# A change to a kernel

A Trainium2 kernel in Tile. Each change is traced through the code before it is run; then its result is given, and at the end why.

## The inputs

From the reference program:

~~~python
D_MODEL = 1024
BATCH = 1
SEQ = 512
DEPTH = 1
N_HEADS = 8
N_KV_HEADS = 2
HEAD_DIM = 64
GQA_GROUP = N_HEADS // N_KV_HEADS
ATTN_DIM = N_HEADS * HEAD_DIM
KV_DIM = N_KV_HEADS * HEAD_DIM
WINDOW = 128
ATTN_BLOCK = 128
ROT_DIM = HEAD_DIM // 4
ROPE_THETA = 500000.0
CONV_DIM = D_MODEL // 2
CONV_WIDTH = 3
SPLIT_SIZES = (ATTN_DIM, KV_DIM, KV_DIM, CONV_DIM, CONV_DIM, CONV_DIM, D_MODEL, D_MODEL)
PROJ_WIDTH = sum(SPLIT_SIZES)
SPLIT_POINTS = tuple(int(v) for v in np.cumsum(SPLIT_SIZES)[:-1])
N_GROUPS = 4
EXPERTS_PER_GROUP = 8
N_EXPERTS = N_GROUPS * EXPERTS_PER_GROUP
TOP_K = 2
D_FF_EXPERT = D_MODEL // 4
MOE_BLOCK = 128
NORM_EPS = 1e-6
MASK_VALUE = -1e30
DEPTH_2 = 2
ROPE_DIM = HEAD_DIM // 4
Q_BLOCK = 128
D_FF = 4 * D_MODEL
A_HEADS = 8
A_NOPE = HEAD_DIM - ROPE_DIM
A_KV_RANK = 256
IDX_HEADS = 8
IDX_DIM = 64
TOPK_MAX = 256
B_HEADS = 8
C_HEADS = 16
C_KV_GROUPS = 2
C_HPG = C_HEADS // C_KV_GROUPS
CMP_LEN = 32
CMP_STRIDE = 16
CMP_HIDDEN = 2 * HEAD_DIM
def setup_inputs(seed=0):
    out = dict(first_inputs(seed))
    for name, value in second_inputs(seed + 1).items():
        if name != "x":
            out[name + "_2"] = value
    return out
def setup_inputs(seed=0):
    import zlib
    import numpy as np
    out = dict(_drawn_inputs(seed))
    spreads = {}
    factors = {'q_norm_g': 6.533,
     'k_norm_g': 6.849,
     'attn_sink': 8.0,
     'b_router_group': 7.468,
     'b_router_expert': 4.617,
     'attn_norm_2': 3.842,
     'a_kv_norm_2': 8.0,
     'a_kidx_norm_2': 6.146,
     'c_b_gate_2': 18.426,
     'c_pe_k_2': 134.875,
     'c_pe_v_2': 188.552,
     'final_norm_2': 22.824,
     'mlp_norm_2': 4.717}
    for name, (base, spread) in spreads.items():
        noise = np.random.default_rng([zlib.crc32(name.encode()), seed]).standard_normal(out[name].shape)
        drawn = base * np.exp(spread * noise) if base else spread * noise
        out[name] = __import__('jax').numpy.asarray(drawn.astype(out[name].dtype))
    for name, factor in factors.items():
        out[name] = (out[name] * factor).astype(out[name].dtype)
    return out
~~~

## The kernel

This version passes the check below. Parts that the changes do not touch are left out, as marked.

~~~python
import math
from collections import deque
from contextlib import ExitStack
import numpy as np
import concourse.bass as bass
import concourse.tile as tile
from concourse import mybir
from concourse._compat import with_exitstack
from concourse.masks import make_identity
F32 = mybir.dt.float32
F32R = mybir.dt.float32r
BF = mybir.dt.bfloat16
I32 = mybir.dt.int32
AF = mybir.ActivationFunctionType
OP = mybir.AluOpType
AX = mybir.AxisListType
T = 512
NT = 4
D = 1024
# ... lines 20 to 22 left out
CAP = 48
M = 64 + CAP
HM = 72
NE = 32
# ... lines 27 to 36 left out
class Weights:
# ... lines 38 to 72 left out
    def split(self):
# ... lines 74 to 91 left out
        for s, eng in zip((slice(0, a), slice(a, shape[-2])), self.engines or (nc.vector, nc.vector)):
            s = (*n, s)
            for d, x, y in sums:
                nc.vector.tensor_tensor(d[s], x[s], y[s], op=OP.subtract)
            nc.scalar.copy(h[s], r[s])
            eng.tensor_tensor(lo[s], r[s], h[s].bitcast(F32), op=OP.subtract)
        k.put(*frees)
# ... lines 99 to 116 left out
    def done(self, hl):
        for t in hl:
            self.k.put(t)
        self.ahead()
class Kern:
    def __init__(self, ctx, tc, I, out, dbg):
        self.ctx, self.tc, self.nc, self.I, self.out = ctx, tc, tc.nc, I, out
# ... lines 124 to 126 left out
        self.big = ep(tc.tile_pool(name="big", bufs=1))
        self.wk = ep(tc.tile_pool(name="wk", bufs=2))
        self.psum = ep(tc.tile_pool(name="psum", bufs=1, space=bass.MemoryType.PSUM))
        self.dram = ep(tc.tile_pool(name="dram", bufs=1, space=bass.MemoryType.DRAM))
# ... lines 131 to 135 left out
    def q(self, shape, dtype, name="q"):
        if not self.freeq:
            raise MemoryError(name + " " + " ".join(sorted(x[1].name for x in self.tag.values())))
        i = self.freeq.popleft()
        if name[0] != "w":
            self.W.reserve = max(0, self.W.reserve - 1)
        t = self.big.tile(shape, dtype, tag=f"q{i}", name=name)
        self.tag[id(t)] = (i, t)
        return t
    def put(self, *ts):
        for t in ts:
            i, _ = self.tag.pop(id(t))
            self.freeq.append(i)
    def bank(self, shape=(128, 512), dtype=F32):
        i = self.freeb.popleft()
        t = self.psum.tile(list(shape), dtype, tag=f"b{i}", name="ps")
        self.tag[id(t)] = (i, t)
        return t
    def free(self, *bs):
        for b in bs:
            i, _ = self.tag.pop(id(b))
            self.freeb.append(i)
    def need(self, n):
        self.W.reserve = n
# ... lines 160 to 166 left out
    def dump(self, name, ap):
# ... lines 168 to 170 left out
        elif name in self.dbg:
            self.nc.sync.dma_start(self.dbg[name], ap)
    def mm3(self, ps, ah, al, bh, bl, first, last):
# ... lines 174 to 176 left out
        mm(ps, al, bh, start=False, stop=last)
# ... lines 178 to 181 left out
    def tm_gen(self, key, xT, nk, n, evac, nu=None):
        banks = [self.bank() for _ in range(NT)]
        nu = nu or len(xT) // nk
        for u in range(nu):
            hl = self.W.take(f"{key}/{u}")
            for t in range(NT):
                for k in range(nk):
                    xh, xl = xT[u * nk + k]
                    s = slice(t * 128, (t + 1) * 128)
                    self.mm3(banks[t][:, :n], xh[:, s], xl[:, s], hl[0][:, k, :n], hl[1][:, k, :n],
# ... lines 192 to 198 left out
            self.W.done(hl)
    def tm_steps(self, key, xT, nk, n, evac, rest):
        for u in range(len(xT) // nk):
            hl = self.W.take(f"{key}/{u}")
            for t in range(NT):
                b = self.bank()
                for k in range(nk):
                    xh, xl = xT[u * nk + k]
                    s = slice(t * 128, (t + 1) * 128)
                    self.mm3(b[:, :n], xh[:, s], xl[:, s], hl[0][:, k, :n], hl[1][:, k, :n], k == 0, k == nk - 1)
# ... lines 209 to 213 left out
            self.W.done(hl)
            for _ in range(rest):
                yield
    def tm_rows(self, key, xT, n, evac, norm):
# ... lines 218 to 220 left out
        for t in range(NT):
            b = self.bank()
# ... lines 223 to 231 left out
        for hl in us:
            self.W.done(hl)
        post(NT - 1, 0)
    def fm(self, keys, xT, nf, evac, pump=0, mix=None):
        n = 0
        for full in self.fm_gen(keys, xT, nf, evac):
# ... lines 238 to 240 left out
            elif mix and n < 6 and full is not None:
                next(mix)
                n += 1
    def fm_gen(self, keys, xT, nf, evac):
# ... lines 245 to 247 left out
        banks = [self.bank() for f in range(n)]
        c = 0
        def part(f, c0, c1):
            hl, s, b = hls[f // nf], slice(f % nf * 128, f % nf * 128 + 128), banks[f]
            for k, (xh, xl) in enumerate(xT):
                self.mm3(b[:, c0:c1], hl[0][:, k, s], hl[1][:, k, s], xh[:, c0:c1], xl[:, c0:c1], k == 0,
# ... lines 254 to 266 left out
    def transposes(self, srcs, rows, evac):
        b = self.bank()
# ... lines 269 to 276 left out
        self.nc.gpsimd.tensor_tensor(dst, src, gB, op=OP.mult)
        self.nc.vector.tensor_scalar(dst, dst, self.norm_scale(src), None, op0=OP.mult)
    def norm_scale(self, src):
        st = self.wk.tile([128, 4], F32, name="nst", bufs=4)
        junk = self.wk.tile([128, D], BF, name="junk", tag="a2", bufs=8)
        self.nc.scalar.activation(junk, src, AF.Square, accum_out=st[:, 0:1])
        self.rsqrt(st[:, 2:3], st[:, 0:1], D, st[:, 1:2], st[:, 3:4])
# ... lines 284 to 289 left out
        for _ in range(3):
# ... lines 291 to 296 left out
    def gain(self, src, queue=None):
        g = self.wk.tile([128, D], F32, name="gB", bufs=1)
        (queue or self.nc.gpsimd).dma_start(g, bc_rows(src, D))
        return g
    def norm_T(self, gB, pool=True):
# ... lines 302 to 304 left out
        def step(t):
            xn = self.wk.tile([128, D], F32, name="xn", tag="a4", bufs=3)
            self.norm_rows(self.xr(t), gB, xn, pool)
            self.split_T(t, xn, hs, ls)
        return [(hs[k // 4][:, k % 4, :], ls[k // 4][:, k % 4, :]) for k in range(8)], step
    def norm_halves(self, gB, use):
        nc, wk, D2 = self.nc, self.wk, D // 2
        held = {}
        def square(x, dst):
            junk = wk.tile([128, D], BF, name="junk", tag="a2", bufs=8)
            nc.scalar.activation(junk[:, 0:D2], x, AF.Square, accum_out=dst)
        def pre(t, h):
            s = slice(h * D2, (h + 1) * D2)
            xn = wk.tile([128, D], F32, name="xn", tag="a4", bufs=3)
            st = wk.tile([128, 4], F32, name="nst", bufs=4)
            held[t] = xn, st
            square(self.xr(t)[:, s], st[:, 0:1])
            nc.vector.tensor_scalar(st[:, 1:2], st[:, 0:1], -0.5 / D, -0.5 * EPS, op0=OP.mult, op1=OP.add)
            nc.vector.tensor_tensor(xn[:, s], self.xr(t)[:, s], gB[:, s], op=OP.mult)
        def post(t, h):
            s, o = slice(h * D2, (h + 1) * D2), slice((1 - h) * D2, (2 - h) * D2)
            xn, st = held.pop(t)
            v, x = nc.vector, self.xr(t)
            p, b, a, r = [st[:, i:i + 1] for i in range(4)]
            square(x[:, o], p)
            v.scalar_tensor_tensor(a, p, -0.5 / D, b, op0=OP.mult, op1=OP.add)
# ... lines 331 to 344 left out
    def split_T(self, t, src, hs, ls):
        nc = self.nc
        for half in range(len(hs)):
            b = self.bank()
# ... lines 349 to 353 left out
            nc.scalar.copy(hs[half][:, :, s], bv)
            nc.vector.tensor_tensor(ls[half][:, :, s], bv, hs[half][:, :, s].bitcast(F32), op=OP.subtract)
            self.free(b)
    def xr(self, t):
        return self.x[t // 2][:, t % 2]
    def get_x(self, src, queue=None):
        self.x = [self.q([128, 2, D], F32, "x") for _ in range(2)]
        for t in range(NT):
            (queue or self.nc.scalar).dma_start(self.xr(t), src[t * 128:(t + 1) * 128])
    def park_x(self):
        for t in range(NT):
            self.nc.scalar.dma_start(self.xd[t * 128:(t + 1) * 128], self.xr(t))
        self.put(*self.x)
    def park_row(self, t):
        self.nc.scalar.dma_start(self.xd[t * 128:(t + 1) * 128], self.xr(t))
    def add_x(self, n):
        def evac(t, b):
            xs = self.xr(t)[:, n * 512:(n + 1) * 512]
            self.nc.vector.tensor_tensor(xs, b, xs, op=OP.add)
        return evac
    def rope(self, v, nh, tiles=range(NT)):
# ... lines 375 to 386 left out
    def head_norm(self, v, n, nh, gB, scale=None):
        nc = self.nc
        st = self.wk.tile([128, 4, NT * nh], F32, name="hst", bufs=1)
        for t in range(NT):
            sq = self.wk.tile([128, nh * n], F32, name="hsq", tag="a2", bufs=8)
# ... lines 392 to 401 left out
    def prep_q(self, v, heads, q1):
        nc = self.nc
        for i, h in enumerate(heads):
            src = self.wk.tile([128, NT, 128], F32, name="qsrc", tag="a2", bufs=8)
            x = v[:, :, h, :]
            nc.vector.tensor_copy(src[:, :, 0:64].bitcast(F32R), x)
            nc.vector.tensor_tensor(src[:, :, 64:128], x, src[:, :, 0:64], op=OP.subtract)
            def evac(b):
                nc.scalar.copy(q1[:, i, :], b)
            self.transposes([src[:, t, :] for t in range(NT)], 128, evac)
    def prep_k(self, v, heads, k1, k2):
        nc = self.nc
        for i, h in enumerate(heads):
            src = self.wk.tile([128, NT, 2, 64], F32, name="qsrc", tag="a2", bufs=8)
            lo = self.wk.tile([128, NT, 2, 64], F32, name="ksrc", tag="a2", bufs=8)
            x = v[:, :, h, None, :].to_broadcast([128, NT, 2, 64])
            nc.vector.tensor_copy(src.bitcast(F32R), x)
            nc.vector.tensor_tensor(lo, x, src, op=OP.subtract)
            self.transposes([flat(src[:, t]) for t in range(NT)], 128,
                            lambda b: nc.scalar.copy(k1[:, i, :], b))
# ... lines 422 to 424 left out
        for k, _ in enumerate(self.attending(items)):
# ... lines 426 to 430 left out
    def attending(self, items, depth=4):
        nc, wk = self.nc, self.wk
# ... lines 433 to 449 left out
        def scores(s, g):
# ... lines 451 to 454 left out
            b = S[s, g] = self.bank()
# ... lines 456 to 475 left out
        def exps(s, g):
            a, i = items[s]
            if g == 0:
                P[s] = wk.tile([128, 1280], F32, name="P", tag="a4", bufs=3)
# ... lines 480 to 501 left out
        def turn(s, g):
            a, i = items[s]
            b, c = self.bank(), 0
# ... lines 505 to 520 left out
        def high(s, g):
            b, ph, pl, _ = PT[s, g]
            if items[s][0].w == 1:
                (nc.vector.tensor_copy if (3 * s + g) % items[s][0].dve == 1 else nc.scalar.copy)(ph, b[:, :ph.shape[1]])
                self.free(b)
                return
            nc.scalar.copy(ph, b[:, :ph.shape[1]])
        def low(s, g):
# ... lines 529 to 531 left out
            nc.vector.tensor_tensor(pl, b[:, :ph.shape[1]], ph.bitcast(F32), op=OP.subtract)
            self.free(b)
        O = []
        def values(s, g):
# ... lines 536 to 539 left out
            if g == 0 and a.opens:
                O.append(self.bank())
# ... lines 542 to 568 left out
        for ring in rings.values():
            self.put(*ring)
    def to_T(self, dh, dl, off=0):
        nc = self.nc
        def fin(i, b, halves):
            r, p = slice(i % 2 * 64, i % 2 * 64 + 64), off + i // 2
            x, engine = b[r], nc.vector
            if halves:
                x, engine = self.wk.tile([128, T], F32, name="osum", tag="a2", bufs=8)[r], nc.gpsimd
                nc.scalar.copy(x, b[64:128])
                nc.vector.tensor_tensor(x, b[0:64], x, op=OP.add)
            nc.scalar.copy(dh[r, p], x)
            engine.tensor_tensor(dl[r, p], x, dh[r, p].bitcast(F32), op=OP.subtract)
# ... lines 582 to 623 left out
class Trunk(Kern):
    def plan(self):
        I, W = self.I, self.W
# ... lines 627 to 652 left out
        for e in range(NE + 1):
            if e < NE:
# ... lines 655 to 701 left out
    def consts(self):
        nc, I, c = self.nc, self.I, self.cst
        self.W.reserve = 13
        self.xd = self.dram.tile([T + CAP, D], F32, name="xd")
        self.hd = self.dram.tile([T, D], F32, name="hd")
        self.scr = self.dram.tile([1, 1], I32, name="scr")
        self.get_x(I["x"][0], nc.sync)
# ... lines 709 to 714 left out
        def tri(name, dtype, fill0, fill, sg, base, op=OP.is_ge):
            m = c.tile([128, 128], dtype, name=name)
            nc.vector.memset(m, fill0)
            nc.gpsimd.affine_select(out=m, in_=m, pattern=[[sg, 128]], compare_op=op, fill=fill, base=base,
                                    channel_multiplier=-sg)
# ... lines 720 to 722 left out
        self.before = tri("before", BF, 1.0, 0.0, 1, -1)
# ... lines 724 to 728 left out
    def consts2(self):
        nc, I, c = self.nc, self.I, self.cst
# ... lines 731 to 749 left out
        self.io32 = c.tile([128, 2, NE], F32, name="io32")
        for i, (st, base) in enumerate(((1, 0), (T, -CAP))):
            nc.gpsimd.iota(self.io32[:, i], pattern=[[st, NE]], base=base, channel_multiplier=0,
                           allow_small_or_imprecise_dtypes=True)
        self.io8 = c.tile([128, 8], F32, name="io8")
        nc.gpsimd.iota(self.io8, pattern=[[1, 8]], base=0, channel_multiplier=0,
                       allow_small_or_imprecise_dtypes=True)
        self.io64 = c.tile([128, 2, CAP], F32, name="io64")
        nc.gpsimd.iota(self.io64, pattern=[[0, 2], [1, CAP]], base=0, channel_multiplier=0,
                       allow_small_or_imprecise_dtypes=True)
        self.tok = c.tile([128, NT], F32, name="tok")
        nc.gpsimd.iota(self.tok, pattern=[[128, NT]], base=1, channel_multiplier=1,
                       allow_small_or_imprecise_dtypes=True)
        self.spare = c.tile([128, 1], F32, name="spare")
        nc.gpsimd.iota(self.spare, pattern=[[0, 1]], base=T + 1, channel_multiplier=1,
                       allow_small_or_imprecise_dtypes=True)
        self.even = c.tile([128, 2], F32, name="even")
        for i in range(2):
            nc.vector.memset(self.even[:, i:i + 1], 1.0 - i)
            nc.gpsimd.affine_select(out=self.even[:, i:i + 1], in_=self.even[:, i:i + 1], pattern=[[0, 1]],
                                    compare_op=OP.is_ge, fill=float(i), base=CAP - 1, channel_multiplier=-1)
    def zeros(self):
        nc = self.nc
        z = self.wk.tile([128, D], F32, name="zero", tag="a4", bufs=3)
        nc.vector.memset(z, 0.0)
        nc.gpsimd.dma_start(self.xd[T:], z[0:CAP])
    def mixer1(self):
# ... lines 777 to 780 left out
        self.put(*self.x)
        self.consts2()
        qt = self.q([128, NT, 8, 64], F32, "qt")
        kt_ = self.wk.tile([128, NT, 2, 64], F32, name="k", tag="a2", bufs=8)
        v, vv = self.q([128, NT, 2, 64], F32, "v"), self.q([128, NT, 1, 128], F32R, "vv")
        self.tm("q", xT, 4, 512, lambda t, b: nc.vector.tensor_copy(flat(qt[:, t]), b))
        def kv_evac(t, b):
            nc.vector.tensor_copy(kt_[:, t], b[:, 0:128].rearrange("p (h c) -> p h c", h=2))
            bv = b[:, 128:256].rearrange("p (h c) -> p h c", h=2)
            nc.scalar.copy(v[:, t], bv[:, 0:1].to_broadcast([128, 2, 64]))
            nc.scalar.copy(vv[:, t, :, 0:64], bv[:, 1:2])
            nc.vector.tensor_tensor(vv[:, t, :, 64:128], bv[:, 1:2], vv[:, t, :, 0:64].bitcast(F32), op=OP.subtract)
# ... lines 793 to 813 left out
        cw = self.wk.tile([4, T], F32, name="cwr", tag="a2", bufs=8)
# ... lines 815 to 817 left out
        b = self.bank()
# ... lines 819 to 822 left out
        for u in range(2):
            self.fm(f"cx{u}", xT, 2, lambda f, b: nc.scalar.copy(cx[:, f], b), pump=1)
            self.fm(f"cc{u}", xT, 2, lambda f, b: nc.vector.tensor_mul(up[:, f], b, cx[:, f]), pump=1)
            def cb_evac(f, b):
                g = u * 2 + f
                cv = self.wk.tile([128, T], F32, name="cv", tag="a2", bufs=8)
# ... lines 829 to 834 left out
                nc.scalar.copy(ch[:, g], cv)
                nc.vector.tensor_tensor(cl[:, g], cv, ch[:, g].bitcast(F32), op=OP.subtract)
            self.fm(f"cb{u}", xT, 2, cb_evac, pump=1)
        self.pump(99)
        self.put(cu)
# ... lines 840 to 842 left out
        def prep2():
# ... lines 844 to 847 left out
            self.put(qt)
# ... lines 849 to 861 left out
        self.put(q1, q1b, k12, v, vv)
# ... lines 863 to 869 left out
        b = self.bank()
# ... lines 871 to 880 left out
        self.put(*self.xq)
# ... lines 882 to 886 left out
        for u in range(2):
            def ap_evac(f, b):
                nc.vector.tensor_mul(sg[0][u][:, f], b, sg[0][u][:, f])
            def cp_evac(f, b):
# ... lines 891 to 893 left out
                nc.scalar.copy(mh[u][:, f], s)
                nc.vector.tensor_tensor(ml[u][:, f], s, mh[u][:, f].bitcast(F32), op=OP.subtract)
            self.fm(f"ap{u}", oT, 4, ap_evac)
            self.fm(f"cp{u}", cT, 4, cp_evac)
        self.put(ch, cl, oh, ol)
        for s in sg:
            self.put(*s)
        self.get_x(self.I["x"][0])
        self.W.look, self.W.cuts = 16, 2
        banks = [[self.bank() for _ in range(2)] for _ in range(NT)]
        def part(hl, u, n, t):
            s = slice(t * 128, (t + 1) * 128)
            for k in range(4):
                self.mm3(banks[t][n], mh[u][:, k, s], ml[u][:, k, s], hl[0][:, k], hl[1][:, k], u + k == 0, u * k == 3)
        for n in range(2):
            hl = self.W.take(f"wo{n}/0")
            for t in range(NT):
                part(hl, 0, n, t)
            self.W.done(hl)
        self.put(mh[0], ml[0])
        self.route_begin()
        us = [self.W.take(f"wo{n}/1") for n in range(2)]
        self.W.cuts, self.W.look = 0, 11
        self.W.ahead()
        for t in range(NT):
            for n in range(2):
                part(us[n], 1, n, t)
                self.add_x(n)(t, banks[t][n])
                self.free(banks[t][n])
            if t > 0:
                self.route_step(t - 1)
        self.put(mh[1], ml[1])
        for hl in us:
            self.W.done(hl)
        self.route_step(NT - 1)
        self.dump("x1", self.x)
    def logits(self, x, b):
        nc, wk = self.nc, self.wk
        hT = [wk.tile([128, 4, 128], F32, name="hT", tag="a2", bufs=8) for _ in range(2)]
        for half in range(2):
            bt = self.bank()
            for i in range(4):
                k = half * 4 + i
                nc.tensor.transpose(bt[:, i * 128:(i + 1) * 128], x[:, k * 128:(k + 1) * 128], self.idf)
            (nc.scalar.copy if half else nc.vector.tensor_copy)(flat(hT[half]), bt)
            self.free(bt)
        for k in range(8):
            nc.tensor.matmul(b, hT[k // 4][:, k % 4], self.wr[:, k], start=k == 0, stop=k == 7)
    def route_begin(self):
        c = self.cst
        self.C = c.tile([128, NT, NE], BF, name="C")
        self.pos = c.tile([128, NT, 2], F32, name="pos")
        self.key = c.tile([128, NT, 2], F32, name="key")
        self.gate = c.tile([128, NT, 2], F32, name="gate")
# ... lines 948 to 953 stand in the diff
        with self.tc.high_priority(400):
            self.route_tile(t)
    def route_tile(self, t):
        nc, wk = self.nc, self.wk
        i = t % 2
        if i == 0:
            self.lb = self.bank()
            self.L = wk.tile([128, 2, 36], F32, name="rL", bufs=2)
        x, o = self.xr(t), self.lb[:, i * 36:(i + 1) * 36]
        h = wk.tile([128, D], F32, name="h2", tag="a4", bufs=3)
        hk, xk, gk = h.rearrange("p (k q) -> p q k", k=8), x.rearrange("p (q k) -> p q k", k=8), self.gB2.rearrange(
            "p (q k) -> p q k", k=8)
        nc.vector.tensor_tensor(hk, xk, gk, op=OP.mult)
        self.logits(x, o)
        r = self.norm_scale(x)
        nc.vector.scalar_tensor_tensor(self.L[:, i], o, r, self.br, op0=OP.mult, op1=OP.add)
        nc.scalar.activation(h, h, AF.Copy, scale=r)
        nc.scalar.dma_start(self.hd[t * 128:(t + 1) * 128], h)
        self.park_row(t)
        if i == 1:
            self.free(self.lb)
            self.route(t // 2, self.L)
        if t == NT - 1:
            self.tables()
    def route(self, p, L):
        nc, wk = self.nc, self.wk
        tt, red, stt = nc.vector.tensor_tensor, nc.vector.tensor_reduce, nc.vector.scalar_tensor_tensor
        ps = slice(2 * p, 2 * p + 2)
        s = wk.tile([128, 10, 2], F32, name="rs", bufs=2)
        oh = wk.tile([128, 2, 4], F32, name="rw", bufs=2)
        top = wk.tile([128, 2, 8], F32, name="rt8", bufs=2)
        ix = wk.tile([128, 2, 8], mybir.dt.uint32, name="rix", bufs=2)
        ef = wk.tile([128, 2, 2], F32, name="ref", bufs=2)
        pr = wk.tile([128, 2, 2, NE], F32, name="rv", tag="a1", bufs=3)
        ER = wk.tile([128, 3, 2, 2 * NE], F32, name="rE", tag="a2", bufs=8)
        E, RI, RG = [ER[:, i].rearrange("p t (k e) -> p t k e", k=2) for i in range(3)]
        self.RI[p], self.RG[p] = RI, RG
        def bc(x, n):
            return x[:, :, None].to_broadcast([128, 2, n])
        G = L[:, :, 0:4]
        red(s[:, 0], G, axis=AX.X, op=OP.max)
        tt(oh, G, bc(s[:, 0], 4), op=OP.is_equal)
# ... lines 996 to 1006 left out
        tt(E, ef[:, :, :, None].to_broadcast([128, 2, 2, NE]),
           self.io32[:, 0, None, None, :].to_broadcast([128, 2, 2, NE]), op=OP.is_equal)
        tt(self.C[:, ps], E[:, :, 0], E[:, :, 1], op=OP.add)
        b = self.bank()
        for i in range(2):
            t, o = 2 * p + i, b[:, i * NE:(i + 1) * NE]
# ... lines 1013 to 1015 left out
        tt(RI, E, self.tok[:, ps, None, None].to_broadcast([128, 2, 2, NE]), op=OP.mult)
        pos = self.pos[:, ps]
        bv = b[:, 0:2 * NE].rearrange("p (t e) -> p t e", t=2)
        tt(pr, E, bv[:, :, None, :].to_broadcast([128, 2, 2, NE]), op=OP.mult)
        self.free(b)
        red(pos, pr, axis=AX.X, op=OP.add)
        P1 = self.P1[p] = wk.tile([128, 4, 2 * CAP], F32, name="P1", tag="a2", bufs=8)
        tt(P1, pos.rearrange("p t k -> p (t k)")[:, :, None].to_broadcast([128, 4, 2 * CAP]),
           flat(self.io64)[:, None, :].to_broadcast([128, 4, 2 * CAP]), op=OP.is_equal)
        def rest():
            tt(oh, G, bc(s[:, 0], 4), op=OP.subtract)
            tt(s[:, 2:4].rearrange("p k t -> p t k"), top[:, :, 0:2], top[:, :, 0:1].to_broadcast([128, 2, 2]),
               op=OP.subtract)
            nc.scalar.activation(oh, oh, AF.Exp)
            nc.scalar.activation(s[:, 2:4], s[:, 2:4], AF.Exp)
            red(s[:, 4], oh, axis=AX.X, op=OP.add)
            tt(s[:, 5], s[:, 2], s[:, 3], op=OP.add)
            tt(s[:, 5], s[:, 4], s[:, 5], op=OP.mult)
            nc.vector.reciprocal(s[:, 6], s[:, 5])
            for k in range(2):
                tt(self.gate[:, ps, k], s[:, 2 + k], s[:, 6], op=OP.mult)
            tt(RG, E, self.gate[:, ps, :, None].to_broadcast([128, 2, 2, NE]), op=OP.mult)
            tt(pr, E, self.io32[:, 1, None, None, :].to_broadcast([128, 2, 2, NE]), op=OP.mult)
            red(self.key[:, ps], pr, axis=AX.X, op=OP.add)
            tt(self.key[:, ps], self.key[:, ps], pos, op=OP.add)
        self.rests.append(rest)
    def tables(self):
        nc = self.nc
        def table(R):
            b = self.bank()
            for p in range(2):
                for i in range(4):
                    nc.tensor.matmul(b[0:2 * CAP, 0:NE], self.P1[p][:, i], R[p][:, i // 2, i % 2], start=p == 0 and i == 0,
                                     stop=p == 1 and i == 3)
            return b
        b = table(self.RI)
        x = self.wk.tile([2 * CAP, 2, NE], F32, name="tmp", tag="a1", bufs=3)
        u, v = x[:, 0], x[:, 1]
        stt = nc.vector.scalar_tensor_tensor
        nc.vector.tensor_scalar(u, b[0:2 * CAP, 0:NE], 0.0, self.spare[0:2 * CAP, 0:1], op0=OP.is_equal, op1=OP.mult)
        stt(v, u, -1.0, b[0:2 * CAP, 0:NE], op0=OP.add, op1=OP.add)
# ... lines 1057 to 1062 stand in the diff
        b = table(self.RG)
        nc.scalar.copy(self.gsl, b[0:2 * CAP, 0:NE])
        self.free(b)
    def moe(self):
        nc, c, wk = self.nc, self.cst, self.wk
        self.put(*self.x)
        XT = {}
        self.W.reserve = 5
        self.W.limit = [u[0] for u in self.W.units].index("bv/0")
        self.W.look, self.W.cuts = 16, 0
        self.W.ahead()
        rows = self.q([2 * CAP, 2, D], F32, "xg")
        self.W.reserve = 0
        self.W.look, self.W.cuts = 16, 2
        with self.tc.issue_after(self.routed.ins):
            self.W.ahead()
        self.W.look, self.W.cuts = 17, 2
        def load(p):
            nc.gpsimd.indirect_dma_start(
                out=rows[:, p % 2], out_offset=None, in_=self.hd[:, :], bounds_check=T - 1, oob_is_err=False,
                in_offset=bass.IndirectOffsetOnAxis(ap=self.gidx[:, p:p + 1], axis=0))
        def xt(p):
            xg = rows[:, p % 2]
            for half in range(2):
                b = self.bank()
                for i in range(4):
                    k = half * 4 + i
                    nc.tensor.transpose(b[:, i * 2 * CAP:(i + 1) * 2 * CAP], xg[:, k * 128:(k + 1) * 128],
                                        self.idf[0:2 * CAP, 0:2 * CAP])
                for e in range(2):
                    x = XT[2 * p + e, half] = wk.tile([128, 4, M], F32R, name="xgT", tag="a2", bufs=8)
                    nc.gpsimd.memset(x[:, :, CAP:64].bitcast(F32), 0.0)
                    bv = b[:, 0:8 * CAP].rearrange("p (k e c) -> p k e c", k=4, e=2)[:, :, e]
                    nc.scalar.copy(x[:, :, 0:CAP], bv)
                    nc.vector.tensor_tensor(x[:, :, 64:M], bv, x[:, :, 0:CAP].bitcast(F32), op=OP.subtract)
                self.free(b)
        H = {}
        hid0 = c.tile([128, 256], F32, name="hid")
        nc.gpsimd.memset(hid0, 0.0)
        def mm2(b, x, h, lo, first, last):
            nc.tensor.matmul(b[0:M], x, h, start=first, stop=False)
            nc.tensor.matmul(b[0:M], x, lo, start=False, stop=last)
        def both(dst, b):
            nc.scalar.copy(dst, b[64:M])
            nc.vector.tensor_tensor(dst, b[0:CAP], dst, op=OP.add)
        def up(e):
            self.W.look = max(3, int(17 - 1.2 * e))
            self.W.cuts = 2 if e < 8 else 1
            b = self.bank()
            for i in range(2):
                hl = self.W.take(f"gu{e}/{i}")
                x = XT.pop((e, i))
                for k in range(4):
                    mm2(b.rearrange("p (w f) -> p w f", w=2), x[:, k], hl[0][:, :, k], hl[1][:, :, k], i + k == 0,
                        i + k == 4)
                if i == 0:
                    self.W.done(hl)
                    if e > 0:
                        hidT(e - 1)
            gu = wk.tile([CAP, 512], F32, name="gu", tag="a2", bufs=8)
            hid = hid0
            sl = wk.tile([CAP, 256], F32, name="sl", tag="a1", bufs=3)
            both(gu, b)
            self.free(b)
            nc.scalar.activation(sl, gu[:, 0:256], AF.Silu)
            nc.vector.scalar_tensor_tensor(hid[0:CAP], gu[:, 256:512], self.gsl[0:CAP, e:e + 1], sl, op0=OP.mult,
                                           op1=OP.mult)
            H[e] = hid
            self.W.done(hl)
        def hidT(e):
            b = self.bank()
            hid = H[e]
            for i in range(2):
                nc.tensor.transpose(b[:, i * 128:(i + 1) * 128], hid[:, i * 128:(i + 1) * 128], self.idf)
            bv = b[:, 0:256].rearrange("p (k c) -> p k c", k=2)
            H[e] = hq = wk.tile([128, 2, HM], F32, name="hT", tag="a1", bufs=3)
            nc.scalar.copy(hq, bv[:, :, 0:HM])
            self.free(b)
# ... lines 1141 to 1160 stand in the diff
        load(0)
        load(1)
        mark = nc.sync.dma_start(self.scr, self.gidx[0:1, 0:1])
        with self.tc.issue_after(mark.ins), self.tc.issue_after(self.routed.ins):
            self.W.ahead()
        b = self.bank()
        for t in range(NT):
            nc.tensor.matmul(b[0:1, 0:NE], self.onesb[:, 0:1], self.C[:, t], start=t == 0, stop=t == NT - 1)
        mf = wk.tile([1, 1], F32, name="ovf", bufs=1)
        mi = wk.tile([1, 1], I32, name="ovi", bufs=1)
        nc.vector.tensor_reduce(mf, b[0:1, 0:NE], axis=AX.X, op=OP.max)
        nc.vector.tensor_copy(mi, mf)
        self.free(b)
        self.most = nc.values_load(mi[0:1, 0:1], min_val=0, max_val=T)
        xt(0)
        load(2)
        for e in range(NE):
            up(e)
            if e > 0:
                down(e - 1)
            if e % 2 == 0 and e + 2 < NE:
# ... lines 1182 to 1197 stand in the diff
        nc, wk, tc, I = self.nc, self.wk, self.tc, self.I
        with tc.If(self.most > CAP):
            h2 = [self.q([128, 2, D], F32, "oh2") for _ in range(2)]
            for t in range(NT):
                nc.sync.dma_start(h2[t // 2][:, t % 2], self.hd[t * 128:(t + 1) * 128])
            gu = [self.q([128, 4, T], F32, "ogu") for _ in range(2)]
            dn = self.q([128, 2, D], F32, "odn")
            oh = self.q([128, NT, 3, 128], F32, "ooh")
            xg = self.q([128, 8 + NT, 128], F32, "oxg")
            xgT, gT = xg[:, 0:8], xg[:, 8:8 + NT]
            yq = self.q([128, 2, D], F32, "oy")
            y, hid, sl, hT = yq[:, 0], yq[:, 1, 0:256], yq[:, 1, 256:512], yq[:, 1, 512:768]
            key = wk.tile([128, 2, NT, 2], F32, name="okey", bufs=1)
            io = wk.tile([128, 128], F32, name="oio", tag="a1", bufs=3)
            nc.gpsimd.iota(io, pattern=[[1, 128]], base=0, channel_multiplier=0,
                           allow_small_or_imprecise_dtypes=True)
            nc.vector.tensor_scalar(key[:, 1], self.pos, float(CAP), -1e6, op0=OP.is_lt, op1=OP.mult)
            nc.vector.tensor_tensor(key[:, 0], self.key, key[:, 1], op=OP.add)
            key = key[:, 0]
            with tc.For_i(0, NE, 1) as e:
                for i in range(2):
                    ks = slice(4 * i, 4 * i + 4)
                    for w, c in ((I["w_gate_e"], 0), (I["w_up_e"], 256)):
                        v = w[0, bass.ds(e, 1)].rearrange("o (p k) f -> p (o k) f", p=128)
                        nc.sync.dma_start(gu[i][:, :, c:c + 256], v[:, ks])
                nc.sync.dma_start(dn, I["w_down_e"][0, bass.ds(e, 1)].rearrange("o (k p) f -> p (o k) f", p=128))
                for blk in range(4):
                    for t in range(NT):
                        for k in range(2):
                            nc.vector.tensor_scalar(oh[:, t, k], io, key[:, t, k:k + 1], None, op0=OP.is_equal)
                        nc.vector.tensor_tensor(oh[:, t, 2], oh[:, t, 0], oh[:, t, 1], op=OP.add)
                        for k in range(2):
                            nc.vector.tensor_scalar(oh[:, t, k], oh[:, t, k], self.gate[:, t, k:k + 1], None,
                                                    op0=OP.mult)
                        nc.vector.tensor_tensor(oh[:, t, 0], oh[:, t, 0], oh[:, t, 1], op=OP.add)
                    nc.vector.tensor_scalar(key, key, -128.0, None, op0=OP.add)
                    for half in range(2):
                        b = self.bank()
                        for i in range(4):
                            c = (half * 4 + i) * 128
                            for t in range(NT):
                                nc.tensor.matmul(b[:, i * 128:(i + 1) * 128], h2[t // 2][:, t % 2, c:c + 128],
                                                 oh[:, t, 2], start=t == 0, stop=t == NT - 1)
                        nc.vector.tensor_copy(flat(xgT[:, half * 4:half * 4 + 4]), b)
                        self.free(b)
                    b = self.bank()
                    for k in range(8):
                        nc.tensor.matmul(b, xgT[:, k], gu[k // 4][:, k % 4], start=k == 0, stop=k == 7)
                    nc.scalar.activation(sl, b[:, 0:256], AF.Silu)
                    nc.vector.tensor_mul(hid, b[:, 256:512], sl)
                    self.free(b)
                    b = self.bank()
                    for i in range(2):
                        nc.tensor.transpose(b[:, i * 128:(i + 1) * 128], hid[:, i * 128:(i + 1) * 128], self.idf)
                    nc.vector.tensor_copy(hT, b[:, 0:256])
                    self.free(b)
                    for n in range(2):
                        s = slice(n * 512, (n + 1) * 512)
                        b = self.bank()
                        for k in range(2):
                            nc.tensor.matmul(b, hT[:, k * 128:(k + 1) * 128], dn[:, k, s], start=k == 0, stop=k == 1)
                        nc.vector.tensor_copy(y[:, s], b)
                        self.free(b)
                    self.transposes([oh[:, t, 0] for t in range(NT)], 128,
                                    lambda b: nc.vector.tensor_copy(flat(gT), b))
                    for t in range(NT):
                        z = wk.tile([128, D], F32, name="oz", tag="a4", bufs=3)
                        for n in range(2):
                            s = slice(n * 512, (n + 1) * 512)
                            b = self.bank()
                            nc.tensor.matmul(b, gT[:, t], y[:, s], start=True, stop=True)
# ... lines 1269 to 1274 stand in the diff
        sub, add = OP.subtract, OP.add
        H = T // 2
        for c in range(4):
            B2, S31, S24 = [[self.q([128, 4, T], F32R, f"hT{i}") for i in "hl"] for _ in range(3)]
            A11 = [wk.tile([128, 4, H], F32R, name="a11", tag="a4", bufs=3) for _ in "hl"]
            z = {}
            def split(dst, k, x):
                nc.scalar.copy(dst[0][:, k], x)
                nc.vector.tensor_tensor(dst[1][:, k], x, dst[0][:, k].bitcast(F32), op=sub)
            def evac(g, b):
                k = g // 2
                r = wk.tile([128, T], F32, name="relu", tag="a2", bufs=8)
                s = z[g % 2] = wk.tile([128, T], F32, name="cv", tag="a2", bufs=8)
                nc.scalar.activation(r, b, AF.Relu)
                nc.vector.tensor_mul(s, r, r)
                tt = nc.vector.tensor_tensor
                if g % 2 == 0:
                    split(A11, k, s[:, 0:H])
                    z["y"] = y = wk.tile([128, T], F32, name="cv", tag="a2", bufs=8)
                    tt(y[:, 0:H], s[:, 0:H], s[:, H:T], op=sub)
                    return
                split(B2, k, s)
                y, e = z["y"], z[0]
                tt(y[:, H:T], e[:, H:T], s[:, H:T], op=add)
                split(S31, k, y)
                w = wk.tile([128, T], F32, name="cv", tag="a2", bufs=8)
                tt(w[:, 0:H], y[:, H:T], e[:, 0:H], op=sub)
                tt(w[:, H:T], s[:, 0:H], w[:, 0:H], op=sub)
                split(S24, k, w)
            for us in ((0, 1), (2,), (3,)) if c == 0 else ((0,), (1,), (2,), (3,)):
                self.fm([f"m{l}u{c}{u}" for u in us], xT, 2, lambda f, b: evac(us[0] * 2 + f, b))
            yT, norm = None, None
            if c == 3:
                self.put(*self.xq)
                if l == 0:
                    self.need(4)
                    yT, norm = self.norm_T2(self.gain(self.I["attn_norm_2"][1]))
                else:
                    norm = self.final()
            lo, hi = slice(0, H), slice(H, T)
            left = {"11": (A11, lo), "T1": (S31, hi), "T2": (S24, lo), "22": (S24, hi), "T3": (S31, lo),
# ... lines 1316 to 1320 left out
            def product(o, i, hl):
                at, th, n = home[o]
                new = (at, i) not in banks
                if new:
                    banks[at, i] = self.bank()
                b, (a, cols) = banks[at, i], left[o]
                s = slice(cols.start + i * 128, cols.start + (i + 1) * 128)
                for k in range(4):
                    mm = nc.tensor.matmul
                    mm(b, a[0][:, k, s], hl[0][:, k], start=new and k == 0, stop=False, skip_group_check=True)
                    mm(b, a[0][:, k, s], hl[1][:, k], start=False, stop=False, skip_group_check=True)
                    mm(b, a[1][:, k, s], hl[0][:, k], start=False, stop=k == 3, skip_group_check=True)
                self.add_x(n)(th * 2 + i, b)
                if o in ("22", "21", "T4"):
                    self.free(banks.pop((at, i)))
            for o in order[:5]:
                hl = self.W.take(f"m{l}d{c}/{o}")
                for i in range(2):
                    product(o, i, hl)
# ... lines 1340 to 1343 left out
                self.W.done(hl)
            if norm:
# ... lines 1346 to 1352 left out
                for hl in us:
                    self.W.done(hl)
            else:
                for o in order[5:]:
                    hl = self.W.take(f"m{l}d{c}/{o}")
                    for i in range(2):
                        product(o, i, hl)
                    self.W.done(hl)
            self.put(*B2, *S31, *S24)
# ... lines 1362 to 1374 left out
    def mixer2(self, xT):
        nc, wk = self.nc, self.wk
        self.need(12)
# ... lines 1378 to 1380 left out
        def s_evac(t, b):
            nc.vector.tensor_copy(ckv[:, t], b[:, 0:256])
            nc.scalar.copy(sm[:, t], b[:, 256:352])
# ... lines 1384 to 1402 left out
        def index():
            for z in range(2):
                iq = self.q([128, 4, T], F32R, "wiq")
                self.prep_q(qi, range(4 * z, 4 * z + 4), iq)
                for i in range(4):
                    h = 4 * z + i
                    for t in range(1, NT):
                        n = (t + 1) * 128
                        b = self.bank()
# ... lines 1412 to 1414 left out
                        r = wk.tile([128, T], F32, name="relu", tag="a2", bufs=8)
# ... lines 1416 to 1423 left out
                self.put(iq)
# ... lines 1425 to 1427 left out
            self.put(qi)
# ... lines 1429 to 1431 left out
        self.need(8)
        bv = self.q([128, NT, 8, 64], F32, "bv")
        def rows_evac(v):
            return lambda t, b: nc.scalar.copy(flat(v[:, t]), b)
# ... lines 1436 to 1454 left out
        nc.vector.tensor_tensor(F, m, g, op=OP.subtract)
        cum = wk.tile([128, NT, 8, 2], F32, name="cum", bufs=1)
        b = self.bank()
# ... lines 1458 to 1464 left out
        nc.vector.tensor_tensor(cum[:, :, :, 1], bc, cum[:, :, :, 0], op=OP.subtract)
# ... lines 1466 to 1476 left out
        for z in range(2):
# ... lines 1478 to 1481 left out
            def q_evac(f, b):
                for s in range(2):
                    p, i = b[s * 64:(s + 1) * 64], 2 * f + s
                    nc.scalar.activation(q1[0:64, i], p, AF.Copy, scale=0.125)
                    nc.vector.scalar_tensor_tensor(q1[64:128, i], p, 0.125, q1[0:64, i].bitcast(F32),
                                                   op0=OP.mult, op1=OP.subtract)
                    nc.vector.tensor_copy(q2[0:64, i], q1[0:64, i].bitcast(F32))
            def k_evac(f, b):
                for s in range(2):
                    p, i = b[s * 64:(s + 1) * 64], 2 * f + s
                    nc.scalar.copy(k1[0:64, i], p)
                    nc.vector.tensor_tensor(k2[0:64, i], p, k1[0:64, i].bitcast(F32), op=OP.subtract)
                    nc.scalar.copy(k1[64:128, i], k1[0:64, i].bitcast(F32))
# ... lines 1495 to 1502 left out
            if z == 0:
                self.need(1)
        self.put(q1, q2, k1, k2, bv, ik)
        self.need(5)
# ... lines 1507 to 1510 left out
        self.put(*self.xq)
        self.need(11)
# ... lines 1513 to 1515 left out
        for t in range(NT):
            b = self.bank()
# ... lines 1518 to 1521 left out
            nc.scalar.copy(ch[:, :, s], bv)
            nc.vector.tensor_tensor(cl[:, :, s], bv, ch[:, :, s].bitcast(F32), op=OP.subtract)
# ... lines 1524 to 1530 left out
        self.tm("uk", cT, 2, 384, lambda t, b: nc.scalar.copy(
            ak[:, t, :, 16:64], b[:, 0:384].rearrange("p (h c) -> p h c", h=8)))
        self.need(7)
        def uv_evac(t, b):
            nc.scalar.copy(flat(av[:, t]), b[:, 0:256])
            bv = b[:, 256:512].rearrange("p (h c) -> p h c", h=4)
            nc.scalar.copy(avv[:, t, :, 0:64], bv)
            nc.vector.tensor_tensor(avv[:, t, :, 64:128], bv, avv[:, t, :, 0:64].bitcast(F32), op=OP.subtract)
        self.tm("uv", cT, 2, 512, uv_evac)
        self.put(cs, cq)
        self.need(9)
# ... lines 1542 to 1545 left out
        def prep(z):
# ... lines 1547 to 1555 left out
            if z:
                self.put(aq, ak)
# ... lines 1558 to 1570 left out
        abo = self.tm_gen("abo0", oT, 4, 512, self.add_x(0), 2)
# ... lines 1572 to 1575 left out
        self.put(*qk, av, avv, sc_q)
        self.W.engines = None
        self.dump("oa", oah.bitcast(F32))
        self.get_x(self.xd)
        self.need(4)
        for _ in abo:
            pass
        xT, norm = self.norm_T2(self.gain(self.I["mlp_norm_2"][0]))
        self.tm_rows("abo1", oT, 512, self.add_x(1), norm)
        self.put(oah, oal, obh, obl)
        return xT
    def compress_w(self, pe, w1, w2):
        nc, wk = self.nc, self.wk
# ... lines 1589 to 1595 left out
    def compress(self, v, w):
        nc, wk = self.nc, self.wk
        pt, w1t, _ = w
        peT = wk.tile([128, 16], F32, name="peT", bufs=1)
        b = self.bank()
# ... lines 1601 to 1605 left out
        for g in range(2):
            src = wk.tile([128, NT, 128], F32, name="qsrc", tag="a2", bufs=8)
# ... lines 1608 to 1619 left out
        b = self.bank()
# ... lines 1621 to 1626 left out
        self.put(w1t, xb)
# ... lines 1628 to 1635 left out
    def mixer3(self, xT):
        nc, wk, I = self.nc, self.wk, self.I
        self.park_x()
        self.need(12)
# ... lines 1640 to 1656 left out
        def split_v(i, v):
            nc.scalar.copy(v2[:, i, :, :, 0:64], v)
            nc.vector.tensor_tensor(v2[:, i, :, :, 64:128], v, v2[:, i, :, :, 0:64].bitcast(F32), op=OP.subtract)
        def one():
# ... lines 1661 to 1666 left out
            b = self.bank()
            nc.tensor.matmul(b[:, 0:64], w2d, hid, start=True, stop=True)
            bv = b[:, 0:64].rearrange("p (g n) -> p g n", g=2)
            nc.scalar.copy(kch[:, :, 96:128], bv)
            nc.vector.tensor_tensor(kcl[:, :, 96:128], bv, kch[:, :, 96:128].bitcast(F32), op=OP.subtract)
# ... lines 1672 to 1676 left out
            b = self.bank()
# ... lines 1678 to 1681 left out
            for i in range(4):
                r = slice(32 * i, 32 * i + 32)
                nc.scalar.copy(vc[r, i, :, 0:64], bv[r])
                nc.vector.tensor_tensor(vc[r, i, :, 64:128], bv[r], vc[r, i, :, 0:64].bitcast(F32), op=OP.subtract)
# ... lines 1686 to 1691 left out
            self.put(kv4)
# ... lines 1693 to 1697 left out
        def two():
# ... lines 1699 to 1704 left out
            self.put(kvB)
# ... lines 1706 to 1709 left out
        nc.gpsimd.affine_select(out=cmk, in_=cmk, pattern=[[128, NT], [0, 4], [-16, 32]], compare_op=OP.is_ge,
                                fill=NEG, base=-31, channel_multiplier=1)
        nc.gpsimd.memset(cmk[:, :, :, 31:32], NEG)
        b = self.bank()
# ... lines 1714 to 1716 left out
        nc.scalar.copy(cmT, b)
        self.free(b)
        q1s, pT, o = {}, {}, {}
        def cmp(z):
            g = z // 2
            b = self.bank()
# ... lines 1723 to 1727 left out
            x = wk.tile([128, T], F32, name="cx", tag="a2", bufs=8)
            nc.scalar.copy(x, b)
            self.free(b)
            yield
            b = self.bank()
# ... lines 1733 to 1736 left out
            p = wk.tile([128, NT * 4, 32], F32, name="cp", tag="a2", bufs=8)
# ... lines 1738 to 1741 left out
            nc.vector.tensor_tensor(p, bv, bc(0), op=OP.subtract)
# ... lines 1743 to 1753 left out
            b = self.bank()
# ... lines 1755 to 1760 left out
            nc.scalar.copy(h, b)
            nc.vector.tensor_tensor(pT[g][:, 1, z % 2], b, h.bitcast(F32), op=OP.subtract)
# ... lines 1763 to 1776 left out
        def within():
            yield from cmp(0)
            yield from prep(1, q0)
            self.put(q0)
            yield from cmp(1)
            yield from dense
            self.put(*self.xq)
            self.need(7)
# ... lines 1785 to 1790 left out
            self.put(q1_)
# ... lines 1792 to 1801 left out
        self.need(8)
# ... lines 1803 to 1843 left out
        def co():
            rows(0)
            yield from self.tm_gen("co0", oT, 4, 512, self.add_x(0), 2)
        co = co()
        for k, _ in enumerate(steps):
# ... lines 1849 to 1852 left out
        self.put(*q1s.values(), *kq, v2, *pT.values(), cc)
        self.dump("o3", o[0][0].bitcast(F32))
        self.get_x(self.xd)
        self.need(4)
        for _ in co:
            pass
        xT, norm = self.norm_T2(self.gain(self.I["mlp_norm_2"][1]))
        self.tm_rows("co1", oT, 512, self.add_x(1), norm)
        self.put(*o[0], *o[1])
        return xT
    def final(self):
        gB = self.gain(self.I["final_norm_2"])
        def use(t, y):
            for h, queue in ((0, self.nc.sync), (1, self.nc.scalar)):
                s = slice(h * D // 2, (h + 1) * D // 2)
# ... lines 1868 to 1881 left out
def kernel_body(ctx, tc, I, out, dbg=None, stop=None):
# ... lines 1883 to 1909 left out
~~~

## The check

Each version is built for the chip and then run in the instruction-level simulator with its race detector on. The run must end, and the outputs must be finite and agree with the reference within bounds. A version can fail by a data race, a semaphore race, a deadlock, NaN or inf, wrong values, a read of memory that it has not written, or a refusal by the build. The simulator fills memory that was never written with NaN and refuses most reads of bytes that still belong to an earlier tile. Tile gives a tile its slot at its first write; tiles of one tag take their slots in the order in which the code first writes them, while other ready work may be reordered; a deadlock over slots is found when the kernel is built. The race detector takes semaphore waits and drains, with what follows from them, as order. Queue order serves between TensorE's matmuls and transposes, except in the row-tile case below; on another engine it does not order a compute instruction's write after an earlier compute instruction's read, whatever the distance. It also counts as data races, when nothing orders them, two engines on one PSUM bank and 32-partition quadrant, reads included; two matmuls from different row tiles of one tiling mode into one bank and quadrant; and two Pool instructions in which different Q7 cores both read or both write the same 16 partitions, the cores being counted from each operand's start partition. A wait on an engine's compute instruction covers its earlier compute instructions. Most reads of SBUF or PSUM bytes last written under another tensor's name are refused, padding included.

## Change 1, to the kernel above

~~~diff
--- before.py
+++ after.py
@@ -948,6 +948,7 @@
         self.gidx = c.tile([2 * CAP, NE // 2], I32, name="gidx")
         self.sidx = c.tile([2 * CAP, NE], I32, name="sidx")
         self.gsl = c.tile([2 * CAP, NE], F32, name="gsl")
+        self.last = c.tile([2 * CAP, 1], F32, name="last")
         self.gB2 = self.gain(self.I["norm2_g"])
         self.P1, self.RI, self.rests, self.RG = {}, {}, [], {}
     def route_step(self, t):
@@ -1057,6 +1058,7 @@
         nc.vector.tensor_scalar(u[:, 0:NE:2], v[:, 0:NE:2], self.even[0:2 * CAP, 0:1], None, op0=OP.mult)
         stt(self.gidx, v[:, 1:NE:2], self.even[0:2 * CAP, 1:2], u[:, 0:NE:2], op0=OP.mult, op1=OP.add)
         self.routed = nc.vector.tensor_copy(self.sidx, v)
+        nc.vector.tensor_copy(self.last, v[:, NE - 1:NE])
         self.free(b)
         for f in self.rests:
             f()
@@ -1141,20 +1143,29 @@
         def down(e):
             hq = H.pop(e)
             w = self.W.take(f"dn{e}")
-            y = wk.tile([CAP, D], F32, name="y", tag="a4", bufs=3)
+            if e == NE - 1:
+                self.yq = self.q([CAP, 2, D], F32R, "y")
+                y = [self.yq[:, i] for i in range(2)]
+            else:
+                y = wk.tile([CAP, D], F32, name="y", tag="a4", bufs=3)
             for n in range(2):
                 b = self.bank()
                 s = slice(n * 512, (n + 1) * 512)
                 for k in range(2):
                     nc.tensor.matmul(b[0:HM], hq[:, k], w[0][:, k, s], start=k == 0, stop=k == 1)
-                if n:
+                if e == NE - 1:
+                    nc.scalar.copy(y[0][:, s], b[0:CAP])
+                    nc.vector.tensor_tensor(y[1][:, s], b[0:CAP], y[0][:, s].bitcast(F32), op=OP.subtract)
+                elif n:
                     nc.scalar.copy(y[:, s], b[0:CAP])
                 else:
                     nc.vector.tensor_copy(y[:, s], b[0:CAP])
                 self.free(b)
             if e >= NE - 3:
-                self.need(5)
+                self.need(6)
             self.W.done(w)
+            if e == NE - 1:
+                return y
             nc.gpsimd.indirect_dma_start(
                 out=self.xd[:, :], in_=y, in_offset=None, compute_op=OP.add,
                 out_offset=bass.IndirectOffsetOnAxis(ap=self.sidx[0:CAP, e:e + 1], axis=0))
@@ -1182,16 +1193,28 @@
                 xt(e // 2 + 1)
                 if e // 2 + 3 < NE // 2:
                     load(e // 2 + 3)
+        self.get_x(self.xd, nc.sync)
+        io = wk.tile([CAP, T], F32, name="iot", tag="a2", bufs=8)
+        nc.gpsimd.iota(io, pattern=[[1, T]], base=0, channel_multiplier=0, allow_small_or_imprecise_dtypes=True)
+        spread = wk.tile([CAP, T], F32R, name="spread", tag="a2", bufs=8)
+        nc.vector.tensor_scalar(spread, io, self.last[0:CAP, 0:1], None, op0=OP.is_equal)
         hidT(NE - 1)
-        down(NE - 1)
+        y = down(NE - 1)
         self.put(rows)
         self.overflow()
         self.W.look, self.W.cuts = 4, 2
         xT, step = self.norm_T(self.gain(self.I["attn_norm_2"][0]), False)
-        self.get_x(self.xd, nc.sync)
         for t in range(NT):
+            for n in range(2):
+                b = self.bank()
+                for z in range(2):
+                    nc.tensor.matmul(b, spread[:, t * 128:(t + 1) * 128], y[z][:, n * 512:(n + 1) * 512],
+                                     start=z == 0, stop=z == 1)
+                self.add_x(n)(t, b)
+                self.free(b)
             step(t)
-        self.put(*self.x)
+        self.put(self.yq)
+        self.park_x()
         self.W.limit = [u[0] for u in self.W.units].index("bq0")
         return xT
     def overflow(self):
@@ -1269,6 +1292,8 @@
                             nc.vector.tensor_copy(z[:, s], b)
                             self.free(b)
                         nc.gpsimd.dma_start(self.xd[t * 128:(t + 1) * 128], z, accum_op=OP.add)
+            for t in range(NT):
+                nc.gpsimd.dma_start(self.xr(t), self.xd[t * 128:(t + 1) * 128])
             self.put(*gu, dn, oh, xg, yq, *h2)
     def mlp(self, l, xT):
         nc, wk = self.nc, self.wk
~~~

### Trace

1. The hunks in order.
- H1: new constant tile `last`, [96,1] F32 (2*CAP = 96).
- H2: a VectorE copy of `v[:, 31:32]` into `last`.
- H3: in `down(31)`, `y` becomes two views of a q slot `yq`, [48,2,1024] F32R, holding high and low parts. `need(5)` becomes `need(6)`. The scatter-add into `xd` is skipped for e = 31.
- H4: `get_x(self.xd)` moves ahead of `hidT(31)`. New tiles `io` and `spread`, [48,512], in tag a2. Per t and n, a PSUM bank takes two matmuls `spread.T @ y[z]` and then `add_x`. `put(*self.x)` becomes `put(self.yq)` and `park_x()`.
- H5: inside `tc.If`, four GpSimd DMAs reload `xr(t)` from `xd`.

2. H1, H2. `v` is `x[:, 1]` of `tmp`, written on all 96 partitions and 32 columns by `stt(v, u, -1.0, b, ...)`. The copy follows it on VectorE, F32 to F32, and Tile tracks the dependency. The value is v = (b==0)*spare − 1 + b.
- A filled slot has b = tok = token+1, so v is the token index, 0 to 511.
- An empty slot in partition p has spare = 513+p, so v = 512+p.
`tmp` is in tag a1, and the new read comes before `rests` run. `last` is written once, in `tables()`, long before its read in `moe`.

3. `spread`. `io[p,j] = j` for j in 0..511 on 48 partitions. `is_equal` against `last[0:48]` gives a one-hot row for a filled slot. For an empty slot (512..559) it gives an all-zero row. Both operands start at partition 0. Is an F32R output from VectorE legal? `nc.vector.tensor_tensor(x[:, :, 64:M], ...)` writes an F32R `xgT` tile, and here 0 and 1 are exact in any rounding. Each tile is 512*4 = 2048 B per partition, the size of `gu` [48,512] F32 in the same tag, so a2 does not grow.

4. Slots of a2 (8). After `up(31)` all `XT` tiles are popped, and their readers are matmuls traced earlier. `io` takes the next slot and is dead after one instruction. `spread` lives until the last spread matmul at t = 3.
Which a2 allocations come in between? `overflow` uses a1 (`oio`) and a4 (`oz`), and none of its printed lines uses a2. Each `step(t)` takes one `junk` in `norm_scale`: junk0 to junk3, four tiles, with seven other slots available. None of them needs the slot of `spread` to be released, so no cycle forms. The bodies of `norm_rows`, `rsqrt` and `split_T` are partly left out.

5. q slots. Before the change, `x` was freed during `overflow`. Now `x` (2 slots) and `yq` (1 slot) are held across it.
`overflow` takes h2 2, gu 2, dn 1, oh 1, xg 1 and its local `yq` 1, which is 8 slots. The local `yq` is a different tile from `self.yq`, so `put` frees the right one.
Trace of `reserve`:
- `down(29)` and `down(30)` set it to 6.
- `get_x` lowers it to 4, and `self.q(..., "y")` lowers it to 3.
- `need(6)` in `down(31)` resets it to 6.
`W.limit` is the index of `bv/0`, set at the head of `moe` and raised only on its last line. At e = 31, `look` is max(3, negative) = 3, so prefetch is bounded by that limit and look. All `gu`/`dn` expert units are returned by `W.done`, and `rows` is put before `overflow`. The pool size and `ahead()` are left out, so the total cannot be formed. `reserve = 13` in `consts` and `look = 17` show a pool well above 8+3. `yq` is 2*1024*4 = 8192 B per partition, the same as `x`.

6. `down(31)`. For n = 0 and 1, `matmul(b[0:72])` fills partitions 0..71. ScalarE copies `b[0:48]` to `y[0][:, s]`. VectorE then reads `b[0:48]` together with `y[0]`.
Do two engines meet on one bank? The Trainium skill (PSUM — Partial Sum Buffer) states that two engines on one bank and quadrant collide, reads included. Here the VectorE instruction reads what the ScalarE copy wrote, so it waits for that copy to complete. It has one PSUM input only. Both halves of `y[0]` and `y[1]` are written over [48,1024] before any read.

7. Moved `get_x`. It is traced after `down(30)`, whose scatter is the last write to `xd` outside the If. `xd` is a pool tile and the scatter names `self.xd[:, :]`, so the four loads wait on its completion. Rows 0..511 were written by `park_row`. The scatter of expert 31 is gone.
After the loads, x holds the residual plus experts 0..30.

8. Spread matmuls. The stationary operand is `spread[:, 128t:128t+128]`, K = 48 and M = 128. The moving operand is `y[z][:, 512n:512n+512]`, K = 48 and N = 512. Both are F32R and start at partition 0. The output fills one bank on 128 partitions.
`start` is set on z = 0 and `stop` on z = 1, which is one group per fresh bank. Both matmuls have their row position at partition 0, so they share a row tile and queue order serves.
- t=0, n=0: tokens 0..127 receive columns 0..511.
- t=3, n=1: tokens 384..511 receive columns 512..1023.

9. Can 0 × NaN enter through empty slots? Row p of `y` for an empty slot comes from `hid[p] = up * gsl * silu`. The gather index of an empty slot is 512+p or more, above `bounds_check=T - 1`, so the gather skips it. The `rows` partition then keeps what an earlier load into slot p%2 left.
If that partition was never written, the transpose in `xt(0)` already reads it, and expert 31 uses pair 15, the eighth load into slot 1. What the simulator puts in a skipped row is not given; the Trainium skill does not say.
A NaN row would also pass through the `xt` transposes. The printed lines do not show a NaN there. With finite rows, `gsl` = 0 makes the `y` row zero. This is the open risk, since the old scatter sent such rows to the spare rows of `xd`.

10. H5 and the If. When `most > 48`, `xd` receives the overflow sums by accumulating DMA. The reload then replaces x with residual + experts 0..30 + overflow. It waits on those writes through tile `xd`, and F32 to F32 needs no cast. The expert 31 spread is added after the If, so nothing is counted twice or lost. When the branch is not taken, x stands as loaded in step 7. The reload is a second write, so it needs no slot allocation inside the If.

11. Tail. `add_x(0)` and `add_x(1)` precede `step(t)`, which reads the completed row. `park_x` writes all four row blocks to `xd` after their adds and then frees `x`. The later `get_x(self.xd)` in `mixer2` reads the full sum. High plus low restores y to near fp32 precision.

12. Weighing. No fault is certain on the printed lines. The possible ones, in the order they would be met, are a `MemoryError` in `q` from three more held slots (step 5) and NaN from a skipped gather row (step 9). The riskiest new access is the spread matmul reading all 48 rows of `y`. Every row is written by `nc.scalar.copy(y[0][:, s], b[0:CAP])` and the subtract after it, and `is_equal` zeroes the weights of the empty ones. The forecast is a pass.

Verdict before the run: it passes the check (chance of passing: 62 in 100).

### Result

The version passed the check. It also gave the right result on a Trainium2 chip.

## Why change 1 passed

A near version deadlocked:

~~~text
DeadlockException: Deadlock detected!
Tile gB_8925 (needed by I-8926, InstDMACopy from kernel.py::299) is waiting for a slot of tag 'gB' (without tag= or offset=, a tile's tag is its name) of pool 'wk' (bufs=1); all of that tag's slots are held by gB_5995.
Tile wr_6466 (needed by I-6467, InstDMACopy from kernel.py::68) is waiting for a slot of tag 'q15' of pool 'big' (bufs=1); all of that tag's slots are held by x_5440.
Tile oz_5593 (needed by I-5468, BassTileConditionalBlock from kernel.py::1220) is waiting for a slot of tag 'a4' of pool 'wk' (bufs=3); only 2 of that tag's slots are held (by y_5454, y_5455), but this control-flow block can't start until as many are free as its body uses.
[cut]
~~~

From that version to this one:

~~~diff
--- before.py
+++ after.py
@@ -1145,5 +1145,6 @@
             w = self.W.take(f"dn{e}")
             if e == NE - 1:
-                y = [wk.tile([CAP, D], F32R, name="y", tag="a4", bufs=3) for _ in "hl"]
+                self.yq = self.q([CAP, 2, D], F32R, "y")
+                y = [self.yq[:, i] for i in range(2)]
             else:
                 y = wk.tile([CAP, D], F32, name="y", tag="a4", bufs=3)
@@ -1162,5 +1163,5 @@
                 self.free(b)
             if e >= NE - 3:
-                self.need(5)
+                self.need(6)
             self.W.done(w)
             if e == NE - 1:
@@ -1213,4 +1214,5 @@
                 self.free(b)
             step(t)
+        self.put(self.yq)
         self.park_x()
         self.W.limit = [u[0] for u in self.W.units].index("bq0")
~~~

The most fragile place is where expert 31's `y` waits. Its last readers, the `spread` matmuls, are traced after `self.overflow()` and write banks whose tags the If body writes first, so it is held across `tc.If(self.most > CAP)`.

The deciding rule comes from the message: a control-flow block "can't start until as many are free as its body uses".

The near version wrote `y = [wk.tile([CAP, D], F32R, name="y", tag="a4", bufs=3) for _ in "hl"]`. That holds 2 of the 3 a4 slots, named in the message as y_5454 and y_5455, and leaves one free. The If body allocates `oz` in a4 once per `blk` and t and needs more than one slot; the message gives no count. The block waits for `y` to be released, while the readers of `y` stand behind the block. The waits of gB_8925 and wr_6466 (slot q15, held by x_5440) are likely downstream of this.

In the kernel before the change `y` also sat in a4, but its last reader, the scatter into `xd`, preceded the If.

Here `self.yq = self.q([CAP, 2, D], F32R, "y")` puts both halves in a q slot of their own. That tag returns to `freeq` only at `self.put(self.yq)`, so `overflow` cannot draw it, and no a4 tile written before the If is read after it.

The trace in hindsight. Step 12 named steps 5 and 9 as the possible faults; no step counted a4 against the If, where the near version failed, and step 4 only noted `oz`.

Step 4 lists "four tiles" between `spread` and its last read: `step(3)` follows that read, so three at most. Step 7 calls the scatter "the last write to `xd` outside the If": `park_x()` writes `xd` later. Step 9 says that `xt(0)` already reads the partition in question: `xt(0)` reads `rows[:, 0]` alone, and slot 1, which pair 15 uses, is first read by `xt(1)`.

Step 4 rested on left-out lines of `norm_rows`, step 5 on a guessed pool size, step 9 on unseen handling of skipped rows. The build settles the `MemoryError` doubt. The NaN doubt did not arise in the simulator or on the chip for these inputs; other routings are not run.

To carry over. When a change moves a tile's last read past a `tc.If` block, list the tags the block's body allocates and count how many slots of each are held across it; the block does not start until as many are free as its body uses.
